# A change to a kernel

A Trainium2 kernel in Tile for eight cores. Each change is traced through the code before it is run; then its result is given, and at the end why.

## The inputs

From the reference program:

~~~python
D_MODEL = 2048
BATCH = 1
SEQ = 256
DEPTH = 1
N_META = 16
HEAD_DIM = 128
FOX_HEADS = 8
SB_HEADS = 8
FOX_WIDTH = FOX_HEADS * HEAD_DIM
SB_WIDTH = SB_HEADS * HEAD_DIM
D_FF = 5632
Q_BLOCK = 128
RMS_EPS = 1e-6
FFN_RESIDUAL_WEIGHT = 0.5
FORGET_BIAS_INIT = 3.0
IN_SIZES = [FOX_WIDTH, FOX_WIDTH, FOX_WIDTH, FOX_HEADS,
            SB_WIDTH, SB_WIDTH, SB_WIDTH,
            D_MODEL, D_MODEL]
IN_PROJ_WIDTH = sum(IN_SIZES)
IN_SPLIT_POINTS = [int(v) for v in np.cumsum(IN_SIZES)[:-1]]
kernel_name = "hybrid_fox_stickbreak_macaron"
_drawn_inputs = setup_float32
def setup_float32(seed: int = 0) -> dict:
    key = jax.random.key(0)
    ks = jax.random.split(key, 20)
    f32 = jnp.float32
    nrm = lambda k, shape, fan_in: jax.random.normal(k, shape, f32) * (fan_in ** -0.5)
    gain = lambda k, shape: 1.0 + 0.02 * jax.random.normal(k, shape, f32)
    return {
        "x": jax.random.normal(ks[0], (BATCH, SEQ, D_MODEL), f32),
        "meta_tokens": jax.random.normal(ks[1], (N_META, D_MODEL), f32),
        "ffn1_norm": gain(ks[2], (DEPTH, D_MODEL)),
        "ffn1_w_gate": nrm(ks[3], (DEPTH, D_MODEL, D_FF), D_MODEL),
        "ffn1_w_up": nrm(ks[4], (DEPTH, D_MODEL, D_FF), D_MODEL),
        "ffn1_w_down": nrm(ks[5], (DEPTH, D_FF, D_MODEL), D_FF),
        "mix_norm": gain(ks[6], (DEPTH, D_MODEL)),
        "w_in": nrm(ks[7], (DEPTH, D_MODEL, IN_PROJ_WIDTH), D_MODEL),
        "b_forget": FORGET_BIAS_INIT + 0.1 * jax.random.normal(ks[8], (DEPTH, FOX_HEADS), f32),
        "fox_q_norm": gain(ks[9], (DEPTH, FOX_HEADS, HEAD_DIM)),
        "fox_k_norm": gain(ks[10], (DEPTH, FOX_HEADS, HEAD_DIM)),
        "w_branch_fox": nrm(ks[11], (DEPTH, FOX_WIDTH, D_MODEL), FOX_WIDTH),
        "w_branch_sb": nrm(ks[12], (DEPTH, SB_WIDTH, D_MODEL), SB_WIDTH),
        "w_out": nrm(ks[13], (DEPTH, D_MODEL, D_MODEL), D_MODEL),
        "ffn2_norm": gain(ks[14], (DEPTH, D_MODEL)),
        "ffn2_w_gate": nrm(ks[15], (DEPTH, D_MODEL, D_FF), D_MODEL),
        "ffn2_w_up": nrm(ks[16], (DEPTH, D_MODEL, D_FF), D_MODEL),
        "ffn2_w_down": nrm(ks[17], (DEPTH, D_FF, D_MODEL), D_FF),
    }
def setup_float32(seed=0):
    import zlib
    import numpy as np
    out = dict(_drawn_inputs(seed))
    spreads = {}
    factors = {'ffn1_norm': 6.221,
     'mix_norm': 5.869,
     'b_forget': 19.374,
     'fox_q_norm': 8.0,
     'fox_k_norm': 8.0,
     'ffn2_norm': 7.493}
    for name, (base, spread) in spreads.items():
        noise = np.random.default_rng([zlib.crc32(name.encode()), seed]).standard_normal(out[name].shape)
        drawn = base * np.exp(spread * noise) if base else spread * noise
        out[name] = __import__('jax').numpy.asarray(drawn.astype(out[name].dtype))
    for name, factor in factors.items():
        out[name] = (out[name] * factor).astype(out[name].dtype)
    return out
def setup_inputs():
    return {k: jnp.asarray(v).astype(jnp.bfloat16) for k, v in setup_float32(0).items()}
~~~

## The kernel

This version passes the check below. Lines that stand in the diff are not repeated here, as marked.

~~~python
import concourse.bass as bass
import concourse.tile as tile
from concourse import mybir
BF = mybir.dt.bfloat16
F32 = mybir.dt.float32
I32 = mybir.dt.int32
ACT = mybir.ActivationFunctionType
OP = mybir.AluOpType
AX = mybir.AxisListType
ALL = ("core_a", "core_b", "hbm")
EPS = 1e-6
L = 272
NEG = -1.0e30
SCALE = 128 ** -0.5
def input_shard_spec():
    d2 = (None, None, ALL)
    d1 = (None, ALL)
    return {
        "ffn1_w_gate": d2, "ffn1_w_up": d2, "ffn1_w_down": d2,
        "ffn2_w_gate": d2, "ffn2_w_up": d2, "ffn2_w_down": d2,
        "w_branch_fox": d2, "w_branch_sb": d2, "w_out": d2,
        "mix_norm": d1, "ffn2_norm": d1, "b_forget": d1,
        "fox_q_norm": (None, ALL, None), "fox_k_norm": (None, ALL, None),
    }
def kernel(tc, ins, outs):
    nc = tc.nc
    pid = nc.sync.partition_id()
    pida = nc.scalar.partition_id()
    with tc.sbuf_pool(name="sb", bufs=1) as sp, tc.psum_pool(name="ps", bufs=8) as pp:
        shared = {}
        def sh(name, shape):
            shared[name] = sp.tile(shape, BF, name=name)
            return shared[name]
        ha = sh("ha", [128, 8, 2 * L])
        hb = sh("hb", [128, 8, 2 * L])
        hc = sh("hc", [128, 8, L])
        hd = sh("hd", [128, 4, L])
        hA = sh("hA", [128, 8, L])
        hB = sh("hB", [128, 8, L])
        oA = sh("oA", [128, 8, 256])
        oB = sh("oB", [128, 8, 256])
        xg = sh("xg", [128, 16, L])
        pr1 = sp.tile([128, 8, 3], F32, name="pr1")
        pr2 = sp.tile([128, 8, 2], F32, name="pr2")
        aps = [t[:] for t in shared.values()] + [pr1[:], pr2[:]]
        with tc.collective(replica_groups=[list(range(8))], shared_outs=aps, sems=24) as cc:
            with tc.manual_schedule():
                body(tc, nc, ins, outs, sp, pp, cc, pid, pida, shared, pr1, pr2)
def body(tc, nc, ins, outs, sp, pp, cc, pid, pida, S, pr1, pr2):
    V, A, P, G = nc.vector, nc.scalar, nc.tensor, nc.gpsimd
    ha, hb, hc, hd, hA, hB, oA, oB, xg = (S[n] for n in ("ha", "hb", "hc", "hd", "hA", "hB", "oA", "oB", "xg"))
    sems = list(cc.sems)
    def t(shape, dt, name, tag=None, bufs=None):
        kw = {}
        if tag:
            kw["tag"] = tag
        if bufs:
            kw["bufs"] = bufs
        return sp.tile(shape, dt, name=name, **kw)
    cnt = [0]
    def bank(dt=F32):
        cnt[0] += 1
        return pp.tile([128, 512 if dt == F32 else 1024], dt, name=f"pb{cnt[0]}", tag="bank")
    loads = []
    def load(dst, src, depth=4):
        i = nc.sync.dma_start(out=dst, in_=src)
        if len(loads) >= depth:
            tc.add_manual_dep(i.ins, loads[-depth].ins.name,
                              mybir.DependencyInfo(mybir.DependencyClass.Sync, mybir.DependencyReason.DATA),
                              reason="bound the loads in flight")
        loads.append(i)
        return i
    def bcast(dst, src, pat, sizes=None):
        s = sems.pop(0)
        kw = {"sizes": sizes} if sizes else {}
        inc = cc.remote_dma_broadcast_einops(dst, src, remote_sem=s, repeat=pat, **kw)
        return lambda: cc.wait_inc(s, inc, acquire=[dst])
    x = ins["x"]
    xv = x[0, :, :].rearrange("(t p) f -> p t f", p=128)
    xt = t([128, 2, 2048], BF, "xt", "x8")
# ... lines 81 to 89 stand in the diff
    onesb = t([128, 128], BF, "onesb")
    mfox = t([128, 128], F32, "mfox")
    msb = t([128, 128], BF, "msb")
    for idt in (ident, identf):
        G.memset(idt[:], 0.0)
        G.affine_select(out=idt[:], in_=idt[:], compare_op=OP.not_equal, fill=1.0, base=0, pattern=[[-1, 128]], channel_multiplier=1)
    V.memset(onesf[:], 1.0)
    V.memset(onesb[:], 1.0)
    G.memset(mfox[:], 0.0)
# ... lines 99 to 120 stand in the diff
        for w in w2:
            G.tensor_copy(w[:, :, 448:512], w[:, :, 896:960])
    def down_load(p):
        w = ins[f"{p}_w_down"][0, :, :].rearrange("(r q) n -> q r n", q=704)
        wr = ins[f"{p}_w_down"][0, :, :].rearrange("(r q) n -> r q n", q=704)
# ... lines 126 to 151 stand in the diff
    pmv = pm[:, 0:288].rearrange("p (k c) -> p k c", c=18)
# ... lines 153 to 159 stand in the diff
                P.transpose(px[:, k * 256 + tt * 128:k * 256 + tt * 128 + 128], xt[:, tt, (q * 4 + k) * 128:(q * 4 + k + 1) * 128], ident[:])
        for k in range(4):
            kk = q * 4 + k
            if k % 2 == 0:
# ... lines 164 to 175 stand in the diff
        t1 = t([128, n], F32, name + "t1", "nrt1%d" % n)
        if pre is not None:
            V.tensor_scalar(xe[:], src, pre, EPS, op0=OP.mult, op1=OP.add)
            src = xe[:]
        V.tensor_scalar(ti[:], src.bitcast(I32), 1, None, op0=OP.logical_shift_right)
        V.tensor_scalar(dst.bitcast(I32), ti[:], -1.0, float(0x5F3759DF), op0=OP.mult, op1=OP.add)
        for _ in range(3):
            V.tensor_tensor(t1[:], dst, dst, op=OP.mult)
# ... lines 184 to 241 stand in the diff
            for j in range(2):
                for r in range(8):
                    out.append((base + j, r, h[:, r, j * n:(j + 1) * n]))
        for r in range(8):
            out.append((4, r, hc[:, r, 0:n]))
# ... lines 247 to 258 stand in the diff
    V.tensor_scalar(gq[:, 0:2], sm[:, 0:2], 0.5, None, op0=OP.mult)
    V.tensor_tensor(gq[:, 2:3], sm[:, 4:5], sm[:, 5:6], op=OP.mult)
    V.tensor_scalar(gq[:, 3:4], sm[:, 6:7], -1.0, None, op0=OP.mult)
    pr = bank(BF)
    for m in range(2):
        P.transpose(pr[:, m * 272:m * 272 + 16], xmo[:, m * 128:(m + 1) * 128], ident[0:16, 0:16])
        for tt in range(2):
            P.transpose(pr[:, m * 272 + 16 + tt * 128:m * 272 + 144 + tt * 128], xo[:, tt, m * 128:(m + 1) * 128], ident[:])
    xres = t([128, 2, L], F32, "xres", "xres")
    xresg = t([128, 2, L], F32, "xresg", "hg")
    for m in range(2):
# ... lines 270 to 472 stand in the diff
        o = (oA, oB)[i]
        for s in range(2):
            for m in range(2):
                for r in range(8):
                    P.matmul(pb[s][:, m * 128:(m + 1) * 128], lhsT=wbr[s][:, r, m * 128:(m + 1) * 128], rhs=o[:, r, s * 128:(s + 1) * 128], start=r == 0, stop=r == 7)
        ms_ = t([128, 2, 128], BF, f"ms{i}", f"snd{i}")
        ta = t([128, 2, 128], F32, f"ta{i}", "inc0")
        tb = t([128, 2, 128], F32, f"tb{i}", "inc1")
        V.tensor_tensor(ta[:], pb[0][:, 0:256].rearrange("p (a b) -> p a b", a=2), sig[0][:, :, i * 128:(i + 1) * 128], op=OP.mult)
        V.tensor_tensor(tb[:], pb[1][:, 0:256].rearrange("p (a b) -> p a b", a=2), sig[1][:, :, i * 128:(i + 1) * 128], op=OP.mult)
        V.tensor_tensor(ms_[:], ta[:], tb[:], op=OP.add)
        waits.append(bcast(mg[i].rearrange("p r (a b) -> p r a b", a=2), ms_[:], "R p a b -> S p R a b"))
    for w in waits:
        w()
    pair_up(w2b)
    h2res = t([128, 2, 256], F32, "h2res", "tgt")
    xgf = xg[:].rearrange("p a b -> p (a b)")
    h2 = [xgf[:, i * 2048:(i + 1) * 2048].rearrange("p (r j f) -> p r j f", r=8, j=2) for i in range(2)]
    h2both = xgf[:, 0:4096].rearrange("p (h r j f) -> p r j h f", h=2, r=8, j=2)
    sqh2 = t([128, 2, 256], BF, "sqh2", "sqh")
    waits = []
    for i in range(2):
        po = bank()
        for m in range(2):
            for kk in range(16):
                r, j = kk // 2, kk % 2
                P.matmul(po[:, m * 128:(m + 1) * 128], lhsT=wo[:, kk, m * 128:(m + 1) * 128], rhs=mg[i][:, r, j * 128:(j + 1) * 128], start=kk == 0, stop=kk == 15)
        h2s = t([128, 2, 128], BF, f"h2s{i}", f"snd{i}")
        c0 = 16 + i * 128
        for m in range(2):
            V.scalar_tensor_tensor(h2s[:, m, :], po[:, m * 128:(m + 1) * 128], sm[:, 2 + m:3 + m], h1g[:, m, c0:c0 + 128], op0=OP.mult, op1=OP.add)
        waits.append(bcast(h2[i], h2s[:], "R p j f -> S p R j f"))
        V.tensor_tensor(h2res[:, :, i * 128:(i + 1) * 128], po[:, 0:256].rearrange("p (a b) -> p a b", a=2), h1res[:, :, c0:c0 + 128], op=OP.add)
        A.activation(sqh2[:, :, i * 128:(i + 1) * 128], h2res[:, :, i * 128:(i + 1) * 128], ACT.Square)
    pq = bank()
    for i in range(2):
        for m in range(2):
            P.matmul(pq[:, i:i + 1], lhsT=sqh2[:, m, i * 128:(i + 1) * 128], rhs=onesb[:, 0:1], start=m == 0, stop=m == 1)
    sown2 = t([128, 2], F32, "sown2")
    V.tensor_copy(sown2[:], pq[:, 0:2])
# ... lines 513 to 527 stand in the diff
        for m in range(2):
            P.transpose(pr_[:, m * 128:(m + 1) * 128], h2res[:, m, i * 128:(i + 1) * 128], identf[:])
        A.copy(res[:, i, :], pr_[:, 0:256])
    HT = hid_tiles(256)
    out = outs[0]
    for i in range(2):
        pd = bank()
        for q, (wt, r, ap) in enumerate(HT):
            P.matmul(pd[:, 0:256], lhsT=ap[:, i * 128:(i + 1) * 128], rhs=wd2[wt][:, r, :], start=q == 0, stop=q == 43)
        fo = t([128, 256], BF, f"fo{i}", f"snd{i}")
        V.scalar_tensor_tensor(fo[:], pd[:, 0:256], 0.5, res[:, i, :], op0=OP.mult, op1=OP.add)
        fin = (oA, oB)[i]
        bcast(fin[:], fo[:], "R p f -> S p R f")()
        nc.sync.dma_start(out=out[0, i * 128:(i + 1) * 128, :].rearrange("p (r f) -> p r f", r=8), in_=fin[:])
~~~

## The check

Each version is built for the chip and then run in the instruction-level simulator with its race detector on. The run must end, and the outputs must be finite and agree with the reference within bounds. A version can fail by a data race, a semaphore race, a deadlock, NaN or inf, wrong values, a read of memory that it has not written, or a refusal by the build. The simulator fills memory that was never written with NaN and refuses most reads of bytes that still belong to an earlier tile. Tile gives a tile its slot at its first write; tiles of one tag take their slots in the order in which the code first writes them, while other ready work may be reordered; a deadlock over slots is found when the kernel is built.

## Change 1, to the kernel above

~~~diff
--- before.py
+++ after.py
@@ -81,9 +81,14 @@
     xm = t([32, 2048], BF, "xm", "w4")
     nc.sync.dma_start(out=xm[0:16, :], in_=ins["meta_tokens"][:, :])
     nc.scalar.dma_start(out=xm[16:17, :], in_=ins["ffn1_norm"][:, :])
+    w1 = []
     for c in range(4):
-        e = nc.sync if c % 2 == 0 else nc.scalar
-        e.dma_start(out=xt[:, :, c * 512:(c + 1) * 512], in_=xv[:, :, c * 512:(c + 1) * 512])
+        (nc.sync if c else nc.scalar).dma_start(out=xt[:, :, c * 512:(c + 1) * 512], in_=xv[:, :, c * 512:(c + 1) * 512])
+        w = t([128, 4, 2, 256], BF, f"ffn1w1{c}", f"w1{c}")
+        for s, nm in enumerate(("ffn1_w_gate", "ffn1_w_up")):
+            nc.sync.dma_start(out=w[:, :, s, :], in_=ins[nm][0, c * 512:(c + 1) * 512, 0:256].rearrange("(k p) n -> p k n", p=128))
+        w1.append([w[:, k, :, :] for k in range(4)])
+    w1 = [k for c in w1 for k in c]
     ident = t([128, 128], BF, "ident")
     identf = t([128, 128], F32, "identf")
     onesf = t([128, 128], F32, "onesf")
@@ -99,22 +104,24 @@
     G.affine_select(out=mfox[:], in_=mfox[:], compare_op=OP.is_ge, fill=NEG, base=0, pattern=[[-1, 128]], channel_multiplier=1)
     G.memset(msb[:], 0.0)
     G.affine_select(out=msb[:], in_=msb[:], compare_op=OP.is_gt, fill=NEG, base=0, pattern=[[-1, 128]], channel_multiplier=1)
-    def gu1_load(p, tag):
-        wg, wu = ins[f"{p}_w_gate"], ins[f"{p}_w_up"]
+    def gu1_load(p):
         w1 = []
-        for c in range(4):
-            w = t([128, 4, 2, 256], BF, f"{p}w1{c}", f"{tag}{c}")
-            for s, src in enumerate((wg, wu)):
-                load(w[:, :, s, :], src[0, c * 512:(c + 1) * 512, 0:256].rearrange("(k p) n -> p k n", p=128))
-            w1.append(w)
+        for c in range(2):
+            w = t([128, 8, 2, 256], BF, f"{p}w1{c}", f"wqk{c}")
+            for h in range(2):
+                for s, nm in enumerate((f"{p}_w_gate", f"{p}_w_up")):
+                    r0 = c * 1024 + h * 512
+                    load(w[:, 4 * h:4 * h + 4, s, :], ins[nm][0, r0:r0 + 512, 0:256].rearrange("(k p) n -> p k n", p=128))
+            w1 += [w[:, k, :, :] for k in range(8)]
         return w1
     def gu2_load(p):
-        wg, wu = ins[f"{p}_w_gate"], ins[f"{p}_w_up"]
         w2 = []
         for c in range(4):
             w = t([128, 4, 960], BF, f"{p}w2{c}", f"w2{c}")
-            for s, src in enumerate((wg, wu)):
-                load(w[:, :, s * 512:s * 512 + 448], src[0, c * 512:(c + 1) * 512, 256:704].rearrange("(k p) n -> p k n", p=128))
+            for h in range(2):
+                for s, nm in enumerate((f"{p}_w_gate", f"{p}_w_up")):
+                    r0 = c * 512 + h * 256
+                    load(w[:, 2 * h:2 * h + 2, s * 512:s * 512 + 448], ins[nm][0, r0:r0 + 256, 256:704].rearrange("(k p) n -> p k n", p=128))
             w2.append(w)
         return w2
     def pair_up(w2):
@@ -126,26 +133,16 @@
         tiles = []
         for j in range(5):
             d = t([128, 8, 256], BF, f"{p}wd{j}", f"wd{j}")
-            load(d[:], w[j * 128:(j + 1) * 128, :, :])
+            for h in range(2):
+                load(d[:, 4 * h:4 * h + 4, :], w[j * 128:(j + 1) * 128, 4 * h:4 * h + 4, :])
             tiles.append(d)
         d = t([128, 4, 256], BF, f"{p}wdr", "wdr")
         for r in range(8):
-            load(d[r * 16:(r + 1) * 16, :, :], wr[r, 640:704, :].rearrange("(c p) n -> p c n", p=16), depth=8)
+            G.dma_start(out=d[r * 16:(r + 1) * 16, :, :], in_=wr[r, 640:704, :].rearrange("(c p) n -> p c n", p=16))
         tiles.append(d)
         return tiles
-    w1 = gu1_load("ffn1", "w1")
     w2 = gu2_load("ffn1")
     pair_up(w2)
-    xo = t([128, 2, 256], BF, "xo")
-    xmo = t([16, 256], BF, "xmo")
-    A.dma_start(out=xo[:], in_=xv[:, :, bass.ds(pida * 256, 256)])
-    A.dma_start(out=xmo[:], in_=ins["meta_tokens"][:, bass.ds(pida * 256, 256)])
-    small = t([128, 8], BF, "small")
-    A.dma_start(out=small[:, 0:2], in_=ins["mix_norm"][:, :].rearrange("a (m p) -> (a p) m", p=128))
-    A.dma_start(out=small[:, 2:4], in_=ins["ffn2_norm"][:, :].rearrange("a (m p) -> (a p) m", p=128))
-    A.dma_start(out=small[:, 4:5], in_=ins["fox_q_norm"][0, :, :].rearrange("a p -> p a"))
-    A.dma_start(out=small[:, 5:6], in_=ins["fox_k_norm"][0, :, :].rearrange("a p -> p a"))
-    A.dma_start(out=small[:, 6:7], in_=ins["b_forget"][:, :].broadcast_to([128, 1]))
     pm = bank(BF)
     for k in range(16):
         P.transpose(pm[:, 18 * k:18 * k + 17], xm[0:17, k * 128:(k + 1) * 128], ident[0:17, 0:17])
@@ -153,7 +150,9 @@
     g1 = t([128, 16], F32, "g1")
     V.tensor_copy(g1[:], pmv[:, :, 16])
     V.tensor_tensor(xg[:, :, 0:16], pmv[:, :, 0:16], g1[:].rearrange("p (k a) -> p k a", a=1).broadcast_to([128, 16, 16]), op=OP.mult)
-    for q in range(4):
+    S1c = t([128, 2, 4], F32, "S1c")
+    junk = oA[:].rearrange("p r f -> p (r f)")
+    def xpose(q):
         px = bank(BF)
         for k in range(4):
             for tt in range(2):
@@ -164,12 +163,9 @@
                 V.tensor_scalar(xg[:, kk, 16:L], px[:, k * 256:k * 256 + 256], g1[:, kk:kk + 1], None, op0=OP.mult)
             else:
                 A.activation(xg[:, kk, 16:L], px[:, k * 256:k * 256 + 256], ACT.Copy, scale=g1[:, kk:kk + 1])
-    S1 = t([128, 4], F32, "S1")
-    V.memset(S1[:], 1.0)
-    junk = oA[:].rearrange("p r f -> p (r f)")
-    for tt in range(2):
-        A.activation(junk, xt[:, tt, :], ACT.Square, accum_out=S1[:, tt:tt + 1])
-    A.activation(junk[0:16, :], xm[0:16, :], ACT.Square, accum_out=S1[0:16, 2:3])
+    def xsquare(q):
+        for tt in range(2):
+            A.activation(junk[:, 0:512], xt[:, tt, q * 512:(q + 1) * 512], ACT.Square, accum_out=S1c[:, tt, q:q + 1])
     def rsqrt(dst, src, n, name, pre=None):
         xe = t([128, n], F32, name + "xe", "nrxe%d" % n)
         ti = t([128, n], I32, name + "ti", "nrti%d" % n)
@@ -184,58 +180,67 @@
             V.scalar_tensor_tensor(t1[:], t1[:], -0.5, src, op0=OP.mult, op1=OP.mult)
             V.scalar_tensor_tensor(dst, t1[:], 1.5, dst, op0=OP.add, op1=OP.mult)
         return src
-    def spread(r, cols, name, width):
-        ps = bank()
+    def diags(r, cols, name):
+        out = []
         for i, (c, off, n) in enumerate(cols):
             d = t([128, 128], F32, f"{name}d{i}", f"diag{i}")
             V.tensor_scalar(d[:, 0:n], identf[:, 0:n], r[:, c:c + 1], None, op0=OP.mult)
-            P.matmul(ps[:, off:off + n], lhsT=onesf[:], rhs=d[:, 0:n], start=True, stop=True)
+            out.append((d, off, n))
+        return out
+    def spread(ds, name, width, places=None):
+        ps = None if places else bank()
         rb = t([128, width], F32, name, "rb", bufs=2)
-        A.copy(rb[:], ps[:, 0:width])
+        for i, (d, off, n) in enumerate(ds):
+            dst = places[i][:, 0:n] if places else ps[:, off:off + n]
+            P.matmul(dst, lhsT=onesf[:], rhs=d[:, 0:n], start=True, stop=True)
+            if places:
+                A.copy(rb[:, off:off + n], dst)
+        if not places:
+            A.copy(rb[:], ps[:, 0:width])
         return rb
     own = [t([128, 2, L], BF, "own0"), t([128, 2, L], BF, "own1"), t([128, L], BF, "own2"), t([64, L], BF, "own3")]
     def glu(dst, pg, pu, rbg, rbu, np_, n, name):
         tg = t([128, L], F32, name + "tg", "tg", bufs=2)
-        sg = t([128, L], BF, name + "sg", "sg", bufs=2)
-        vu = t([128, L], BF, name + "vu", "vu", bufs=2)
+        vu = t([128, L], F32, name + "vu", "vu", bufs=2)
         V.tensor_tensor(tg[0:np_, 0:n], pg, rbg, op=OP.mult)
-        A.activation(sg[0:np_, 0:n], tg[0:np_, 0:n], ACT.Silu)
+        A.activation(tg[0:np_, 0:n], tg[0:np_, 0:n], ACT.Silu)
         V.tensor_tensor(vu[0:np_, 0:n], pu, rbu, op=OP.mult)
-        V.tensor_tensor(dst, sg[0:np_, 0:n], vu[0:np_, 0:n], op=OP.mult)
-    def ffn_gu(p, w1, w2, rhs1, rhs2, n, get_rb):
-        waits = []
+        V.tensor_tensor(dst, tg[0:np_, 0:n], vu[0:np_, 0:n], op=OP.mult)
+    def ffn_gu(p, w1, w2, pass1, rhs, n, get_rb):
         b1 = [bank() for _ in range(4)]
-        for off, wd, rf in rhs1:
-            for k in range(16):
-                for j in range(2):
-                    for s in range(2):
-                        P.matmul(b1[2 * j + s][:, off:off + wd], lhsT=w1[k // 4][:, k % 4, s, j * 128:(j + 1) * 128], rhs=rf(k), start=k == 0, stop=k == 15)
-        rb = get_rb()
-        for j in range(2):
-            glu(own[0][:, j, 0:n], b1[2 * j][:, 0:n], b1[2 * j + 1][:, 0:n], rb[:, 0:n], rb[:, 0:n], 128, n, f"{p}a{j}")
+        def step1(k, off, wd, ap):
+            for j in range(2):
+                for s in range(2):
+                    P.matmul(b1[2 * j + s][:, off:off + wd], lhsT=w1[k][:, s, j * 128:(j + 1) * 128], rhs=ap, start=k == 0, stop=k == 15)
+        pass1(step1)
         b2 = [bank() for _ in range(4)]
+        rb = None
         for k in range(16):
             for j in range(2):
                 for s in range(2):
-                    for off, wd, ap in rhs2(k):
-                        P.matmul(b2[2 * j + s][:, off:off + wd], lhsT=w2[k // 4][:, k % 4, s * 512 + j * 128:s * 512 + (j + 1) * 128], rhs=ap, start=k == 0, stop=k == 15)
-        ov = own[0][:, :, 0:n]
-        waits.append(bcast(ha[:, :, 0:2 * n].rearrange("p r (j f) -> p r j f", j=2), ov, "R p j f -> S p R j f"))
+                    P.matmul(b2[2 * j + s][:, 0:n], lhsT=w2[k // 4][:, k % 4, s * 512 + j * 128:s * 512 + (j + 1) * 128], rhs=rhs(k), start=k == 0, stop=k == 15)
+            if k == 5:
+                rb = get_rb([b[:, 272:512] for b in b1])
+                for j in range(2):
+                    glu(own[0][:, j, 0:n], b1[2 * j][:, 0:n], b1[2 * j + 1][:, 0:n], rb[:, 0:n], rb[:, 0:n], 128, n, f"{p}a{j}")
+        w_a = bcast(ha[:, :, 0:2 * n].rearrange("p r (j f) -> p r j f", j=2), own[0][:, :, 0:n], "R p j f -> S p R j f")
         for j in range(2):
             glu(own[1][:, j, 0:n], b2[2 * j][:, 0:n], b2[2 * j + 1][:, 0:n], rb[:, 0:n], rb[:, 0:n], 128, n, f"{p}b{j}")
+        w_b = bcast(hb[:, :, 0:2 * n].rearrange("p r (j f) -> p r j f", j=2), own[1][:, :, 0:n], "R p j f -> S p R j f")
+        w_a()
         b3 = [bank() for _ in range(3)]
         for k in range(16):
-            w = w2[k // 4][:, k % 4, :]
-            for i, lt in enumerate((w[:, 256:384], w[:, 768:896], w[:, 384:512])):
-                for off, wd, ap in rhs2(k):
-                    P.matmul(b3[i][:, off:off + wd], lhsT=lt, rhs=ap, start=k == 0, stop=k == 15)
-        waits.append(bcast(hb[:, :, 0:2 * n].rearrange("p r (j f) -> p r j f", j=2), own[1][:, :, 0:n], "R p j f -> S p R j f"))
+            P.matmul(b3[2][:, 0:n], lhsT=w2[k // 4][:, k % 4, 384:512], rhs=rhs(k), start=k == 0, stop=k == 15)
+        glu(own[3][:, 0:n], b3[2][0:64, 0:n], b3[2][64:128, 0:n], rb[0:64, 0:n], rb[64:128, 0:n], 64, n, f"{p}d")
+        w_d = bcast(hd[:, :, 0:n], own[3][:, 0:n], "R (c p) f -> S (R p) c f", {"p": 16})
+        for i in range(2):
+            for k in range(16):
+                P.matmul(b3[i][:, 0:n], lhsT=w2[k // 4][:, k % 4, 256 + 512 * i:384 + 512 * i], rhs=rhs(k), start=k == 0, stop=k == 15)
+        w_b()
         glu(own[2][:, 0:n], b3[0][:, 0:n], b3[1][:, 0:n], rb[:, 0:n], rb[:, 0:n], 128, n, f"{p}c")
-        waits.append(bcast(hc[:, :, 0:n], own[2][:, 0:n], "R p f -> S p R f"))
-        glu(own[3][:, 0:n], b3[2][0:64, 0:n], b3[2][64:128, 0:n], rb[0:64, 0:n], rb[64:128, 0:n], 64, n, f"{p}d")
-        waits.append(bcast(hd[:, :, 0:n], own[3][:, 0:n], "R (c p) f -> S (R p) c f", {"p": 16}))
-        for w in waits:
-            w()
+        w_c = bcast(hc[:, :, 0:n], own[2][:, 0:n], "R p f -> S p R f")
+        w_d()
+        w_c()
     def hid_tiles(n):
         out = []
         for h, base in ((ha, 0), (hb, 2)):
@@ -247,12 +252,37 @@
         for c in range(4):
             out.append((5, c, hd[:, c, 0:n]))
         return out
-    def rb1f():
-        r1 = t([128, 4], F32, "r1")
+    S1 = t([128, 4], F32, "S1")
+    V.memset(S1[:], 1.0)
+    r1 = t([128, 4], F32, "r1")
+    d1 = []
+    def ffn1_pass1(step):
+        xpose(0)
+        xpose(1)
+        xsquare(0)
+        for q in range(4):
+            for k in range(4):
+                step(q * 4 + k, 0, L, xg[:, q * 4 + k, :])
+            if q < 2:
+                xpose(q + 2)
+                xsquare(q + 1)
+        xsquare(3)
+        A.activation(oB[0:16, :, :].rearrange("p r f -> p (r f)"), xm[0:16, :], ACT.Square, accum_out=S1[0:16, 2:3])
+        V.tensor_reduce(S1[:, 0:2], S1c[:], axis=AX.X, op=OP.add)
         rsqrt(r1[:, 0:3], S1[:, 0:3], 3, "n1", pre=1.0 / 2048)
-        return spread(r1, [(0, 16, 128), (1, 144, 128), (2, 0, 16)], "rb1", L)
+        d1.extend(diags(r1, [(0, 16, 128), (1, 144, 128), (2, 0, 16)], "rb1"))
     wd1 = down_load("ffn1")
-    ffn_gu("ffn1", w1, w2, [(0, L, lambda k: xg[:, k, :])], lambda k: [(0, L, xg[:, k, :])], L, rb1f)
+    xo = t([128, 2, 256], BF, "xo")
+    xmo = t([16, 256], BF, "xmo")
+    nc.sync.dma_start(out=xo[:], in_=xv[:, :, bass.ds(pid * 256, 256)])
+    nc.sync.dma_start(out=xmo[:], in_=ins["meta_tokens"][:, bass.ds(pid * 256, 256)])
+    small = t([128, 8], BF, "small")
+    nc.sync.dma_start(out=small[:, 0:2], in_=ins["mix_norm"][:, :].rearrange("a (m p) -> (a p) m", p=128))
+    nc.sync.dma_start(out=small[:, 2:4], in_=ins["ffn2_norm"][:, :].rearrange("a (m p) -> (a p) m", p=128))
+    nc.sync.dma_start(out=small[:, 4:5], in_=ins["fox_q_norm"][0, :, :].rearrange("a p -> p a"))
+    nc.sync.dma_start(out=small[:, 5:6], in_=ins["fox_k_norm"][0, :, :].rearrange("a p -> p a"))
+    nc.sync.dma_start(out=small[:, 6:7], in_=ins["b_forget"][:, :].broadcast_to([128, 1]))
+    ffn_gu("ffn1", w1, w2, ffn1_pass1, lambda k: xg[:, k, :], L, lambda pl: spread(d1, "rb1", L, pl))
     sm = t([128, 8], F32, "sm")
     V.tensor_copy(sm[:, 0:7], small[:, 0:7])
     gq = t([128, 4], F32, "gq")
@@ -270,203 +300,245 @@
         A.copy(xres[:, m, :], pr[:, m * 272:(m + 1) * 272])
         A.activation(xresg[:, m, :], pr[:, m * 272:(m + 1) * 272], ACT.Copy, scale=sm[:, m:m + 1])
     wi = ins["w_in"][0, :, :].rearrange("(r m p) n -> p m r n", m=2, p=128)
-    wqk = [[t([128, 4, 6, 128], BF, f"wqk{m}{h}", f"wqk{2 * m + h}") for h in range(2)] for m in range(2)]
+    wqk = [t([128, 8, 6, 128], BF, f"wqk{m}", f"wqk{m}") for m in range(2)]
     wgt = [[t([128, 8, 256], BF, f"wgt{m}{i}", f"w1{2 * m + i}") for i in range(2)] for m in range(2)]
     wf = t([128, 2, 8, 1], BF, "wf")
     offs = (0, 1024, 3080, 4104, 2048, 5128)
     for m in range(2):
-        for h in range(2):
-            for i, o in enumerate(offs):
-                load(wqk[m][h][:, :, i, :], wi[:, m, 4 * h:4 * h + 4, bass.ds(pid * 128 + o, 128)])
+        for i, o in enumerate(offs):
+            load(wqk[m][:, :, i, :], wi[:, m, :, bass.ds(pid * 128 + o, 128)])
         load(wf[:, m, :, :], wi[:, m, :, bass.ds(pid + 3072, 1)])
-    for m in range(2):
-        for i, o in enumerate((6152, 8200)):
-            load(wgt[m][i][:], wi[:, m, :, bass.ds(pid * 256 + o, 256)])
+    for i, o in enumerate((6152, 8200)):
+        for m in range(2):
+            for h in range(2):
+                load(wgt[m][i][:, 4 * h:4 * h + 4, :], wi[:, m, 4 * h:4 * h + 4, bass.ds(pid * 256 + o, 256)])
     wbr = [t([128, 8, 256], BF, f"wbr{i}", ("w4", "w4b")[i]) for i in range(2)]
     for i, nm in enumerate(("w_branch_fox", "w_branch_sb")):
-        load(wbr[i][:], ins[nm][0, :, :].rearrange("(r p) n -> p r n", p=128))
+        v = ins[nm][0, :, :].rearrange("(r p) n -> p r n", p=128)
+        for h in range(2):
+            load(wbr[i][:, 4 * h:4 * h + 4, :], v[:, 4 * h:4 * h + 4, :])
     wo = t([128, 16, 256], BF, "wo", "x8")
-    load(wo[:], ins["w_out"][0, :, :].rearrange("(k p) n -> p k n", p=128))
+    for h in range(4):
+        load(wo[:, 4 * h:4 * h + 4, :], ins["w_out"][0, h * 512:(h + 1) * 512, :].rearrange("(k p) n -> p k n", p=128))
+    w1b = gu1_load("ffn2")
     w2b = gu2_load("ffn2")
-    w1b = gu1_load("ffn2", "wqk")
-    wd2 = down_load("ffn2")
     hs = t([128, 2, L], BF, "hs")
     h1res = t([128, 2, L], F32, "h1res")
     sqh = t([128, 2, L], BF, "sqh", "sqh")
     HT = hid_tiles(L)
-    waits = []
+    w_h = []
     for m in range(2):
         pd = bank()
         for i, (wt, r, ap) in enumerate(HT):
             P.matmul(pd[:, 0:L], lhsT=wd1[wt][:, r, m * 128:(m + 1) * 128], rhs=ap, start=i == 0, stop=i == 43)
         V.scalar_tensor_tensor(hs[:, m, :], pd[:, 0:L], gq[:, m:m + 1], xresg[:, m, :], op0=OP.mult, op1=OP.add)
-        waits.append(bcast((hA, hB)[m][:], hs[:, m, :], "R p f -> S p R f"))
+        w_h.append(bcast((hA, hB)[m][:], hs[:, m, :], "R p f -> S p R f"))
         V.scalar_tensor_tensor(h1res[:, m, :], pd[:, 0:L], 0.5, xres[:, m, :], op0=OP.mult, op1=OP.add)
         A.activation(sqh[:, m, :], h1res[:, m, :], ACT.Square)
+        if m == 1:
+            w_h[0]()
     kt = [(0, 128), (128, 128), (256, 16)]
+    QT = [(16, 144), (144, 272)]
+    wff = t([128, 2, 8], F32, "wff")
+    V.tensor_copy(wff[:], wf[:, :, :, 0])
+    h1g = t([128, 2, L], F32, "h1g", "hg")
+    bq = [bank() for _ in range(6)]
     pq = bank()
     sown = t([128, 4], F32, "sown")
     V.memset(sown[:], 256.0)
-    for i, (o, n) in enumerate(kt):
-        for m in range(2):
-            P.matmul(pq[0:n, i:i + 1], lhsT=sqh[:, m, o:o + n], rhs=onesb[:, 0:1], start=m == 0, stop=m == 1)
-    V.tensor_copy(sown[:, 0:2], pq[:, 0:2])
-    V.tensor_copy(sown[0:16, 2:3], pq[0:16, 2:3])
-    waits.append(bcast(pr1[:], sown[:, 0:3], "R p f -> S p R f"))
-    for w in waits:
-        w()
-    h1g = t([128, 2, L], F32, "h1g", "hg")
+    facc = t([128, L], F32, "facc", "facc")
+    ftmp = t([128, L], F32, "ftmp", "inc0")
+    def facc_add(m, r):
+        h = (hA, hB)[m]
+        if m == 0 and r == 0:
+            G.tensor_scalar(facc[:], h[:, r, :], wff[:, m, r:r + 1], None, op0=OP.mult)
+        else:
+            G.tensor_scalar(ftmp[:], h[:, r, :], wff[:, m, r:r + 1], None, op0=OP.mult)
+            G.tensor_tensor(facc[:], facc[:], ftmp[:], op=OP.add)
+    def cmm(m, r, i):
+        P.matmul(bq[i][:, 0:L], lhsT=wqk[m][:, r, i, :], rhs=(hA, hB)[m][:, r, :], start=m == 0 and r == 0, stop=m == 1 and r == 7)
+    for r in range(8):
+        for i in range(6):
+            cmm(0, r, i)
+        if r == 2:
+            for i, (o, n) in enumerate(kt):
+                for m in range(2):
+                    P.matmul(pq[0:n, i:i + 1], lhsT=sqh[:, m, o:o + n], rhs=onesb[:, 0:1], start=m == 0, stop=m == 1)
+            V.tensor_copy(sown[:, 0:2], pq[:, 0:2])
+            V.tensor_copy(sown[0:16, 2:3], pq[0:16, 2:3])
+            w_s = bcast(pr1[:], sown[:, 0:3], "R p f -> S p R f")
+            w_h[1]()
+            w_s()
+    shA = t([128, 128], F32, "shA")
+    shB = t([128, 128], F32, "shB")
+    for sh_, base in ((shA, -16), (shB, 112)):
+        G.memset(sh_[:], 0.0)
+        G.affine_select(out=sh_[:], in_=sh_[:], compare_op=OP.not_equal, fill=1.0, base=base, pattern=[[-1, 128]], channel_multiplier=1)
+    for m in range(2):
+        for r in range(8):
+            facc_add(m, r)
     for m in range(2):
         G.tensor_scalar(h1g[:, m, :], h1res[:, m, :], sm[:, 2 + m:3 + m], None, op0=OP.mult)
-    wff = t([128, 2, 8], F32, "wff")
-    V.tensor_copy(wff[:], wf[:, :, :, 0])
-    bq = [bank() for _ in range(6)]
-    facc = t([128, L], F32, "facc", "facc")
-    for m, h in enumerate((hA, hB)):
-        for r in range(8):
-            for i in range(6):
-                P.matmul(bq[i][:, 0:L], lhsT=wqk[m][r // 4][:, r % 4, i, :], rhs=h[:, r, :], start=m == 0 and r == 0, stop=m == 1 and r == 7)
-            if m == 0 and r == 0:
-                V.tensor_scalar(facc[:], h[:, r, :], wff[:, m, r:r + 1], None, op0=OP.mult)
-            else:
-                V.scalar_tensor_tensor(facc[:], h[:, r, :], wff[:, m, r:r + 1], facc[:], op0=OP.mult, op1=OP.add)
-        if m == 0:
-            ssum = t([128, 4], F32, "ssum")
-            V.tensor_reduce(ssum[:, 0:3], pr1[:].rearrange("p r c -> p c r"), axis=AX.X, op=OP.add)
-            ms2 = t([128, 4], F32, "ms2")
-            r2 = t([128, 4], F32, "r2")
-            V.tensor_scalar(ms2[:, 0:3], ssum[:, 0:3], 1.0 / 2048, EPS, op0=OP.mult, op1=OP.add)
-            rsqrt(r2[:, 0:3], ms2[:, 0:3], 3, "n2")
-    rb2 = spread(r2, [(0, 0, 128), (1, 128, 128), (2, 256, 16)], "rb2", L)
+    ssum = t([128, 4], F32, "ssum")
+    ms2 = t([128, 4], F32, "ms2")
+    r2 = t([128, 4], F32, "r2")
+    V.tensor_reduce(ssum[:, 0:3], pr1[:].rearrange("p r c -> p c r"), axis=AX.X, op=OP.add)
+    V.tensor_scalar(ms2[:, 0:3], ssum[:, 0:3], 1.0 / 2048, EPS, op0=OP.mult, op1=OP.add)
+    rsqrt(r2[:, 0:3], ms2[:, 0:3], 3, "n2")
+    d2 = diags(r2, [(0, 0, 128), (1, 128, 128), (2, 256, 16)], "rb2")
     sqq = t([128, 2, L], BF, "sqq", "sqh")
     qf = t([128, L], BF, "qf")
     kf = t([128, L], BF, "kf")
     qs = t([128, L], BF, "qs")
     ks = t([128, L], BF, "ks")
     vT = [t([128, L], BF, f"vT{i}") for i in range(2)]
-    A.activation(sqq[:, 0, :], bq[0][:, 0:L], ACT.Square)
-    A.activation(sqq[:, 1, :], bq[1][:, 0:L], ACT.Square)
-    V.scalar_tensor_tensor(qs[:], bq[2][:, 0:L], SCALE, rb2[:], op0=OP.mult, op1=OP.mult)
-    V.tensor_tensor(ks[:], bq[3][:, 0:L], rb2[:], op=OP.mult)
-    A.activation(qf[:], bq[0][:, 0:L], ACT.Copy, scale=gq[:, 2:3])
-    pf = bank()
-    P.matmul(pf[:, 0:1], lhsT=sqq[:, 0, 16:144], rhs=onesb[:, 0:1], start=True, stop=True)
-    P.matmul(pf[:, 1:2], lhsT=sqq[:, 0, 144:272], rhs=onesb[:, 0:1], start=True, stop=True)
-    for i, (o, n) in enumerate(kt):
-        P.matmul(pf[0:n, 2 + i:3 + i], lhsT=sqq[:, 1, o:o + n], rhs=onesb[:, 0:1], start=True, stop=True)
-    pff = bank()
-    P.matmul(pff[:, 0:L], lhsT=onesf[:], rhs=facc[:], start=True, stop=True)
-    pe = bank()
+    mse = t([128, 8], F32, "mse")
     sff = t([128, 8], F32, "sff")
     ff = t([128, 8], F32, "ff")
+    for r in range(8):
+        cmm(1, r, 0)
+    A.activation(sqq[:, 0, :], bq[0][:, 0:L], ACT.Square)
+    for r in range(8):
+        cmm(1, r, 1)
+    A.activation(sqq[:, 1, :], bq[1][:, 0:L], ACT.Square)
+    rb2 = spread(d2, "rb2", L)
+    A.activation(qf[:], bq[0][:, 0:L], ACT.Copy, scale=gq[:, 2:3])
+    P.matmul(pq[:, 8:9], lhsT=shA[:], rhs=ms2[:, 0:1], start=True, stop=False)
+    P.matmul(pq[:, 8:9], lhsT=shB[:], rhs=ms2[:, 1:2], start=False, stop=True)
+    P.matmul(pq[:, 9:10], lhsT=shA[:], rhs=ms2[:, 1:2], start=True, stop=False)
+    P.matmul(pq[:, 9:10], lhsT=shB[:], rhs=ms2[:, 2:3], start=False, stop=True)
     V.memset(sff[:], 1.0)
-    shA = t([128, 128], F32, "shA")
-    shB = t([128, 128], F32, "shB")
-    for sh_, base in ((shA, -16), (shB, 112)):
-        G.memset(sh_[:], 0.0)
-        G.affine_select(out=sh_[:], in_=sh_[:], compare_op=OP.not_equal, fill=1.0, base=base, pattern=[[-1, 128]], channel_multiplier=1)
-    V.memset(ms2[16:128, 2:3] if False else ms2[:, 3:4], 0.0)
-    P.matmul(pe[:, 0:1], lhsT=shA[:], rhs=ms2[:, 0:1], start=True, stop=False)
-    P.matmul(pe[:, 0:1], lhsT=shB[:], rhs=ms2[:, 1:2], start=False, stop=True)
-    P.matmul(pe[:, 1:2], lhsT=shA[:], rhs=ms2[:, 1:2], start=True, stop=False)
-    P.matmul(pe[:, 1:2], lhsT=shB[:], rhs=ms2[:, 2:3], start=False, stop=True)
-    mse = t([128, 8], F32, "mse")
-    V.tensor_copy(mse[:, 0:2], pe[:, 0:2])
-    V.tensor_copy(mse[:, 2:5], ms2[:, 0:3])
-    V.tensor_scalar(mse[:, 0:5], mse[:, 0:5], EPS, None, op0=OP.mult)
-    V.scalar_tensor_tensor(sff[:, 0:4], pf[:, 0:4], 1.0 / 128, mse[:, 0:4], op0=OP.mult, op1=OP.add)
-    V.scalar_tensor_tensor(sff[0:16, 4:5], pf[0:16, 4:5], 1.0 / 128, mse[0:16, 4:5], op0=OP.mult, op1=OP.add)
+    V.tensor_scalar(mse[:, 0:2], pq[:, 8:10], EPS, None, op0=OP.mult)
+    V.tensor_scalar(mse[:, 2:5], ms2[:, 0:3], EPS, None, op0=OP.mult)
+    for r in range(8):
+        cmm(1, r, 2)
+    P.matmul(pq[:, 16:17], lhsT=sqq[:, 0, 16:144], rhs=onesb[:, 0:1], start=True, stop=True)
+    P.matmul(pq[:, 17:18], lhsT=sqq[:, 0, 144:272], rhs=onesb[:, 0:1], start=True, stop=True)
+    for i, (o, n) in enumerate(kt):
+        P.matmul(pq[0:n, 18 + i:19 + i], lhsT=sqq[:, 1, o:o + n], rhs=onesb[:, 0:1], start=True, stop=True)
+    V.scalar_tensor_tensor(qs[:], bq[2][:, 0:L], SCALE, rb2[:], op0=OP.mult, op1=OP.mult)
+    for r in range(8):
+        cmm(1, r, 3)
+    V.scalar_tensor_tensor(sff[:, 0:4], pq[:, 16:20], 1.0 / 128, mse[:, 0:4], op0=OP.mult, op1=OP.add)
+    V.scalar_tensor_tensor(sff[0:16, 4:5], pq[0:16, 20:21], 1.0 / 128, mse[0:16, 4:5], op0=OP.mult, op1=OP.add)
     rsqrt(ff[:, 0:5], sff[:, 0:5], 5, "n3")
+    d3 = diags(ff, [(2, 0, 128), (3, 128, 128), (4, 256, 16)], "fkb")
+    V.tensor_tensor(ks[:], bq[3][:, 0:L], rb2[:], op=OP.mult)
     V.tensor_scalar(ff[:, 0:2], ff[:, 0:2], SCALE, None, op0=OP.mult)
-    fkb = spread(ff, [(2, 0, 128), (3, 128, 128), (4, 256, 16)], "fkb", L)
-    V.tensor_tensor(kf[:], bq[1][:, 0:L], fkb[:], op=OP.mult)
-    V.tensor_tensor(vT[0][:], bq[4][:, 0:L], rb2[:], op=OP.mult)
-    V.tensor_tensor(vT[1][:], bq[5][:, 0:L], rb2[:], op=OP.mult)
-    fl = t([128, L], F32, "fl", "facc")
-    V.tensor_tensor(fl[:], pff[:, 0:L], rb2[:], op=OP.mult)
+    for r in range(8):
+        cmm(1, r, 4)
+    P.matmul(pq[:, 128:128 + L], lhsT=onesf[:], rhs=facc[:], start=True, stop=True)
+    fl = t([128, L], F32, "fl", "vu", bufs=2)
+    V.tensor_tensor(fl[:], pq[:, 128:128 + L], rb2[:], op=OP.mult)
     spf = t([128, L], F32, "spf", "spz0")
     A.activation(spf[:], fl[:], ACT.Softplus, scale=-1.0, bias=gq[:, 3:4])
     D = t([128, L], F32, "D")
     V.tensor_tensor_scan(D[:], spf[:], spf[:], 0.0, op0=OP.add, op1=OP.bypass)
     Dm = [t([128, L], F32, f"Dm{i}") for i in range(2)]
-    QT = [(16, 144), (144, 272)]
     for i, (o, nk) in enumerate(QT):
+        G.tensor_tensor(Dm[i][:, o:o + 128], D[:, o:o + 128], mfox[:], op=OP.add)
         G.tensor_copy(Dm[i][:, 0:o], D[:, 0:o])
-        G.tensor_tensor(Dm[i][:, o:o + 128], D[:, o:o + 128], mfox[:], op=OP.add)
+    fkb = spread(d3, "fkb", L)
+    V.tensor_tensor(kf[:], bq[1][:, 0:L], fkb[:], op=OP.mult)
+    for r in range(8):
+        cmm(1, r, 5)
+    pz, pl = bank(), bank()
+    zo = (0, 144)
+    for i, (o, nk) in enumerate(QT):
+        c = zo[i]
+        P.matmul(pz[:, c:c + nk], lhsT=qs[:, o:o + 128], rhs=ks[:, 0:nk], start=True, stop=False)
+        P.matmul(pz[:, c + o:c + o + 128], lhsT=ident[:], rhs=msb[:], start=False, stop=True)
+    for i, (o, nk) in enumerate(QT):
+        P.matmul(pl[:, zo[i]:zo[i] + nk], lhsT=qf[:, o:o + 128], rhs=kf[:, 0:nk], start=True, stop=True)
+    spz = []
+    for i, (o, nk) in enumerate(QT):
+        s = t([128, L], F32, f"spz{i}", f"spz{i}")
+        A.activation(s[:, 0:nk], pz[:, zo[i]:zo[i] + nk], ACT.Softplus)
+        spz.append(s)
+    Vt = [t([128, 3, 128], BF, f"V{i}") for i in range(2)]
+    V.tensor_tensor(vT[0][:], bq[4][:, 0:L], rb2[:], op=OP.mult)
     sig = [t([128, 2, 256], BF, f"sig{i}") for i in range(2)]
-    for i in range(2):
-        pg = bank()
-        for m2 in range(2):
-            for kk in range(16):
-                m, r = kk // 8, kk % 8
-                P.matmul(pg[:, m2 * 256:(m2 + 1) * 256], lhsT=wgt[m][i][:, r, m2 * 128:(m2 + 1) * 128], rhs=(hA, hB)[m][:, r, 16:L], start=kk == 0, stop=kk == 15)
+    def gate_mm(i, m2, pg):
+        for kk in range(16):
+            m, r = kk // 8, kk % 8
+            P.matmul(pg[:, m2 * 256:(m2 + 1) * 256], lhsT=wgt[m][i][:, r, m2 * 128:(m2 + 1) * 128], rhs=(hA, hB)[m][:, r, 16:L], start=kk == 0, stop=kk == 15)
+    def gate_out(i, pg):
         tgt = t([128, 2, 256], F32, f"tgt{i}", "tgt")
         for m2 in range(2):
             V.tensor_tensor(tgt[:, m2, :], pg[:, m2 * 256:(m2 + 1) * 256], rb2[:, 16:L], op=OP.mult)
         A.activation(sig[i][:], tgt[:], ACT.Tanh, scale=0.5)
         G.tensor_scalar(sig[i][:], sig[i][:], 0.5, 0.5, op0=OP.mult, op1=OP.add)
-    pz = []
-    for i, (o, nk) in enumerate(QT):
-        b = bank()
-        P.matmul(b[:, 0:nk], lhsT=qs[:, o:o + 128], rhs=ks[:, 0:nk], start=True, stop=False)
-        P.matmul(b[:, o:o + 128], lhsT=ident[:], rhs=msb[:], start=False, stop=True)
-        pz.append(b)
-    pl = []
-    for i, (o, nk) in enumerate(QT):
-        b = bank()
-        P.matmul(b[:, 0:nk], lhsT=qf[:, o:o + 128], rhs=kf[:, 0:nk], start=True, stop=True)
-        pl.append(b)
-    Vt = [t([128, 3, 128], BF, f"V{i}") for i in range(2)]
-    for i in range(2):
+    def fox(i):
+        o, nk = QT[i]
+        T = t([128, L], F32, f"T{i}", "tg", bufs=2)
+        V.scalar_tensor_tensor(T[:, 0:nk], pl[:, zo[i]:zo[i] + nk], ff[:, i:i + 1], Dm[i][:, 0:nk], op0=OP.mult, op1=OP.add)
+        mx = t([128, 1], F32, f"mx{i}")
+        V.tensor_reduce(mx[:], T[:, 0:nk], axis=AX.X, op=OP.max, negate=True)
+        e = t([128, L], BF, f"e{i}", f"e{i}")
+        sm_ = t([128, 1], F32, f"sme{i}")
+        A.activation(e[:, 0:nk], T[:, 0:nk], ACT.Exp, bias=mx[:, 0:1], accum_out=sm_[:])
+        return e, sm_
+    def sb(i):
+        o, nk = QT[i]
+        inc = t([128, L], F32, f"inc{i}", f"inc{i}")
+        V.tensor_tensor_scan(inc[:, 0:nk][:, ::-1], spz[i][:, 0:nk][:, ::-1], spz[i][:, 0:nk][:, ::-1], 0.0, op0=OP.add, op1=OP.bypass)
+        V.tensor_tensor(inc[:, 0:nk], pz[:, zo[i]:zo[i] + nk], inc[:, 0:nk], op=OP.subtract)
+        w = t([128, L], BF, f"w{i}", f"w{i}")
+        A.activation(w[:, 0:nk], inc[:, 0:nk], ACT.Exp)
+        return w
+    def fnorm(i, e, sm_):
+        nk = QT[i][1]
+        rs = t([128, 1], F32, f"rs{i}")
+        V.reciprocal(rs[:], sm_[:])
+        pn = t([128, L], BF, f"pn{i}", f"pn{i}")
+        V.tensor_scalar(pn[:, 0:nk], e[:, 0:nk], rs[:, 0:1], None, op0=OP.mult)
+        return pn
+    def vtrans(i):
         pv = bank(BF)
         for j, (o, n) in enumerate(kt):
             P.transpose(pv[0:n, j * 128:(j + 1) * 128], vT[i][:, o:o + n], ident[:])
         A.copy(Vt[i][:, 0:2, :], pv[:, 0:256].rearrange("p (a b) -> p a b", a=2))
         A.copy(Vt[i][0:16, 2, :], pv[0:16, 256:384])
-    spz = []
-    for i, (o, nk) in enumerate(QT):
-        s = t([128, L], F32, f"spz{i}", f"spz{i}")
-        A.activation(s[:, 0:nk], pz[i][:, 0:nk], ACT.Softplus)
-        spz.append(s)
-    PW = [[None, None], [None, None]]
-    for i, (o, nk) in enumerate(QT):
-        T = t([128, L], F32, f"T{i}", "tg", bufs=2)
-        V.scalar_tensor_tensor(T[:, 0:nk], pl[i][:, 0:nk], ff[:, i:i + 1], Dm[i][:, 0:nk], op0=OP.mult, op1=OP.add)
-        mx = t([128, 1], F32, f"mx{i}")
-        V.tensor_reduce(mx[:], T[:, 0:nk], axis=AX.X, op=OP.max, negate=True)
-        e = t([128, L], BF, f"e{i}", f"e{i}")
-        sm_ = t([128, 1], F32, f"sme{i}")
-        A.activation(e[:, 0:nk], T[:, 0:nk], ACT.Exp, bias=mx[:, 0:1], accum_out=sm_[:])
-        inc = t([128, L], F32, f"inc{i}", f"inc{i}")
-        V.tensor_tensor_scan(inc[:, 0:nk][:, ::-1], spz[i][:, 0:nk][:, ::-1], spz[i][:, 0:nk][:, ::-1], 0.0, op0=OP.add, op1=OP.bypass)
-        V.tensor_tensor(inc[:, 0:nk], pz[i][:, 0:nk], inc[:, 0:nk], op=OP.subtract)
-        w = t([128, L], BF, f"w{i}", f"w{i}")
-        A.activation(w[:, 0:nk], inc[:, 0:nk], ACT.Exp)
-        rs = t([128, 1], F32, f"rs{i}")
-        V.reciprocal(rs[:], sm_[:])
-        pn = t([128, L], BF, f"pn{i}", f"pn{i}")
-        V.tensor_scalar(pn[:, 0:nk], e[:, 0:nk], rs[:, 0:1], None, op0=OP.mult)
-        PW[i] = [pn, w]
-    osend = []
-    waits = []
-    for i, (o, nk) in enumerate(QT):
-        po = bank()
+    w_o = []
+    def attend(i, ws):
+        o, nk = QT[i]
+        po, pt = bank(), bank(BF)
         os_ = t([128, 2, 128], BF, f"os{i}", f"snd{i}")
         kts = [(a, min(n, nk - a)) for a, n in kt if a < nk]
-        pt = bank(BF)
+        nf = len(kts) - 1
         pT = t([128, 2, 3, 128], BF, f"pT{i}")
-        for hd_ in range(2):
+        for h in (1, 0):
             for j, (a, n) in enumerate(kts):
-                P.transpose(pt[0:n, hd_ * 384 + j * 128:hd_ * 384 + (j + 1) * 128], PW[i][hd_][:, a:a + n], ident[:])
+                P.transpose(pt[0:n, h * 384 + j * 128:h * 384 + (j + 1) * 128], ws[h][:, a:a + n], ident[:])
+            cp = V.tensor_copy if h else A.copy
+            cp(pT[:, h, 0:nf, :], pt[:, h * 384:h * 384 + nf * 128].rearrange("p (a b) -> p a b", a=nf))
+            cp(pT[0:16, h, nf, :], pt[0:16, h * 384 + nf * 128:h * 384 + nf * 128 + 128])
+        for h in (1, 0):
             for j, (a, n) in enumerate(kts):
-                V.tensor_copy(pT[0:n, hd_, j, :], pt[0:n, hd_ * 384 + j * 128:hd_ * 384 + (j + 1) * 128])
-            for j, (a, n) in enumerate(kts):
-                P.matmul(po[:, hd_ * 128:(hd_ + 1) * 128], lhsT=Vt[hd_][0:n, j, :], rhs=pT[0:n, hd_, j, :], start=j == 0, stop=j == len(kts) - 1)
+                P.matmul(po[:, h * 128:(h + 1) * 128], lhsT=Vt[h][0:n, a // 128, :], rhs=pT[0:n, h, j, :], start=j == 0, stop=j == len(kts) - 1)
         A.copy(os_[:], po[:, 0:256].rearrange("p (a b) -> p a b", a=2))
-        waits.append(bcast((oA, oB)[i][:].rearrange("p r (a b) -> p r a b", a=2), os_[:], "R p a b -> S p R a b"))
-    for w in waits:
-        w()
-    mg = [hA[:, :, 0:256], hB[:, :, 0:256]]
+        w_o.append(bcast((oA, oB)[i][:].rearrange("p r (a b) -> p r a b", a=2), os_[:], "R p a b -> S p R a b"))
+    pgF, pgS = bank(), bank()
+    gate_mm(0, 0, pgF)
+    w0 = sb(0)
+    e0 = fox(0)
+    vtrans(0)
+    V.tensor_tensor(vT[1][:], bq[5][:, 0:L], rb2[:], op=OP.mult)
+    vtrans(1)
+    gate_mm(0, 1, pgF)
+    w1_ = sb(1)
+    p0 = fnorm(0, *e0)
+    e1 = fox(1)
+    attend(0, (p0, w0))
+    gate_mm(1, 0, pgS)
+    p1 = fnorm(1, *e1)
+    attend(1, (p1, w1_))
+    w_o[0]()
+    w_o[1]()
+    gate_out(0, pgF)
+    gate_mm(1, 1, pgS)
+    gate_out(1, pgS)
+    mg = [ha[:, :, 0:256], hb[:, :, 0:256]]
     waits = []
     for i in range(2):
         pb = [bank(), bank()]
@@ -513,15 +585,18 @@
     waits.append(bcast(pr2[:], sown2[:], "R p f -> S p R f"))
     for w in waits:
         w()
-    def rb3f():
+    wd2 = down_load("ffn2")
+    def ffn2_pass1(step):
+        for i in range(2):
+            for k in range(16):
+                step(k, i * 128, 128, h2[i][:, k // 2, k % 2, :])
         s3 = t([128, 2], F32, "s3")
         V.tensor_reduce(s3[:], pr2[:].rearrange("p r c -> p c r"), axis=AX.X, op=OP.add)
         r3 = t([128, 2], F32, "r3")
         rsqrt(r3[:], s3[:], 2, "n4", pre=1.0 / 2048)
-        return spread(r3, [(0, 0, 128), (1, 128, 128)], "rb3", 256)
-    hk = lambda i, k: h2[i][:, k // 2, k % 2, :]
-    ffn_gu("ffn2", w1b, w2b, [(0, 128, lambda k: hk(0, k)), (128, 128, lambda k: hk(1, k))],
-           lambda k: [(0, 256, h2both[:, k // 2, k % 2, :, :])], 256, rb3f)
+        d4.extend(diags(r3, [(0, 0, 128), (1, 128, 128)], "rb3"))
+    d4 = []
+    ffn_gu("ffn2", w1b, w2b, ffn2_pass1, lambda k: h2both[:, k // 2, k % 2, :, :], 256, lambda pl: spread(d4, "rb3", 256, pl))
     res = t([128, 2, 256], F32, "res", "xres")
     for i in range(2):
         pr_ = bank()
~~~

### Trace

1. Hunks in order.
- Prologue: the `ffn1` `w1` loads move here, four `[128,4,2,256]` tiles on tags `w10..w13`, flattened to 16 APs; only `c == 0` of `xt` goes on scalar.
- `gu1_load`: two `[128,8,2,256]` tiles on `wqk0/1`; `gu2_load` splits each load in two.
- `down_load`: halves; the `wdr` pieces go on `G.dma_start`. The `xo`, `xmo`, `small` loads move to sync with `pid`.
- `xpose`, `xsquare`, `S1c`: x work is split by chunk; the `xm` square goes into `oB`.
- `diags`/`spread`: split; `places` puts the broadcast in spare `b1` columns. `glu` drops `sg`; `vu` is F32.
- `ffn_gu`: `rb` at `k == 5`; `b3[2]` first; waits moved.
- `ffn1_pass1`; weights `wqk` as two tiles; split loads; `w1b` before `w2b`.
- Mixer: `facc` on GpSimd, small sums all in `pq`, `pz`/`pl` one bank each, `attend`, `mg` in `ha/hb`.
- FFN2: `wd2` loaded late, `ffn2_pass1`, `d4`.

2. Prologue. `w[:, k, :, :]` gives `[128,2,256]`, and `w1[k][:, s, j*128:...]` gives `[128,128]`. k=0 is c=0 rows 0..127; k=7 is c=1, k index 3, rows 896..1023; k=15 is rows 1920..2047. For `ffn2`, `w1 += [w[:, k, :, :] for k in range(8)]`: h=1 writes k 4..7 from `r0 = c*1024 + 512`. Right.

3. Tag sizes. Old `wqk` was 4 × 6144 B, now 2 × 12288 B, equal at 24576. `sg` gave up 2×544 B, `vu` grew by 2×544 B. `S1c` is small. `w1b` at 8192 B fits under 12288. No real growth.

4. FFN1 pass 1, PE order: `xpose(0)`, `xpose(1)`, steps 0..3, `xpose(2)`, steps 4..7, `xpose(3)`, steps 8..15. Each `xg[:, q*4+k, :]` is written before its step; columns 0:16 come from `pm`. Squares run for q=0,1,2 in the loop, then `xsquare(3)`, so all eight `S1c` columns exist before `tensor_reduce(S1[:, 0:2], S1c[:])`, which gives `[128,2]` in F32. `V.memset(S1[:], 1.0)` is before both writes. Rows 16.. of column 2 hold 1.0, finite.

5. PSUM slots in FFN1: `pm`, px0, px1, four `b1`, px2 make 8; px3 takes the slot of `pm`, freed by the vector reads of `pmv`. Then `b2` needs 4 beside `b1`: 8 in all, with every px freed by xg writes. `b3` (3) needs slots of `b1`, whose last readers are the `glu` calls coded at k=5. Those need only `rb`, whose matmuls go into `b1` itself. No cycle.

6. Do the `rb` matmuls damage `b1`? `b[:, 272:512]`, n up to 128, columns 272..399, with start=True. The Trainium skill's PSUM page says a first matmul clears bits over the bank, not data. `b1` sums at 0:272 ended at k=15, so nothing accumulates there later. The `b2` groups open at k=5 lie in other banks. The three copies cover rb columns 16:144, 144:272 and 0:16, all of L. For FFN2, 0:128 and 128:256.

7. `ffn_gu` lines: `b3[i]` uses `256 + 512*i`: 256:384 gate, 768:896 up; `b3[2]` 384:512 holds gate and the paired copy. Every core issues send a, send b, then `w_a()`; send d, then `w_b()`; send c, then `w_d()`, `w_c()`. Each wait follows its own send in code on all cores: no ring. Semaphores: 4+2+1+2+2+2+1+4+2 = 20 of 24, each used once.

8. Junk writes in `oA`/`oB`: can a peer's attention output arrive first? The squares feed `S1c`/`S1`, `r1`, `rb`, `own`, and so the sends that peers need before any attention send. Ordered by data, `oB` included.

9. Sync queue: `wqk`, `wgt` (free after pass 1), `wbr` (`w4` free after the `xm` square), `wo` (`x8` free after `xsquare(3)`), then `w1b`, which waits for the last `cmm`. `w2b` waits behind it. Before the change the w1b wait also stood ahead of the hs sends in code; no weight needed for `cmm` stands behind it. `wd2` now comes after the `pr2` wait, with `wd` tiles long free. `pid` belongs to sync, matching `nc.sync.dma_start(out=xo[:]`. The GpSimd pieces neither cast nor transpose, and write 8×16 partitions of `wdr`.

10. Mixer banks: `bq` 6, `pq` 7, `rb2` spread 8; both `pd` are freed by vector reads. `fkb` reuses a slot after the `rb2` copy. Before `pz`, `pl`: bq0..3 are read out; live are bq4, bq5, `pz`, `pl`. Then `pgF`, `pv`; after `vT[1]`, bq5 goes. `attend` adds `po`, `pt`, plus `pgS`: within 8.

11. `pq` shared by several groups: 0:3, 8:10, 16:21, 128:400. The two-matmul sums at column 8 run back to back, then column 9; no start=True falls inside a pair. V reads `pq[:, 16:20]`, all 128 rows written (columns 18, 19 have n=128); column 20 is read on 0:16 only. Concurrent PE writes and V reads of one bank are serialised within a tensor by Tile.

12. `pz`: group 0 at 0:144, mask at 16:144; group 1 at 144:416, mask at 288:416. Group 0 is complete before group 1 clears bits. `bq[i]` groups stay open from `cmm(0,0,i)` to `cmm(1,7,i)`, each alone in its bank; `pq` sums at r=2 are elsewhere.

13. Availability: `w_h[0]()` precedes `cmm(0, ...)`; `w_h[1]()` and `w_s()` precede `cmm(1, ...)` and `pr1`. `facc_add` reads SBUF only, legal for GpSimd; the first trip initialises `facc`. `ftmp` on `inc0` is released before `sb(0)`. `d2` diagonals are consumed by `spread(d2)` in code before `d3` takes `diag0..2`. `ff[:, 0:2]` scaling leaves columns 2..4 alone. `fl` uses a free `vu` slot; `spf` is read by the D scan before `spz0`.

14. `attend`: i=0, nk=144, kts (0,128),(128,16), nf=1; i=1, nk=272, nf=2. Copies fill slices 0..nf-1 on 128 rows and slice nf on 0:16, just what the matmuls read. `Vt[h][0:n, a // 128, :]` matches.

15. `mg` in `ha/hb`: are a peer's FFN1 reads done? They finish before its second hs send, awaited through `w_h[1]()`. FFN2 sends into `ha/hb` come after both `h2` waits, and a peer sends h2 only after its `wo` matmuls for that half. Late gate reads of `hA/hB` now meet no remote write. Closed by the changed `mg` line.

16. FFN2: `step(k, i*128, 128, ...)` finishes half 0 over k before half 1 starts in the bank. `d4 = []` is bound before `ffn_gu` runs. `rb3` takes a slot after `gate_out` has read `rb2`.

17. No fault was met. The riskiest new access is the remote merge write into `ha/hb`, closed by `w_h[1]()` before and the `h2` waits after; next is the `rb` matmul in `b1`, closed by the finished groups. Code behind the unseen send helper is a small remainder. The forecast is a pass.

Verdict before the run: it passes the check (chance of passing: 84 in 100).

### Result

The version passed the check.

## Why change 1 passed

A near version failed with a data race:

~~~text
concourse.bass_interp.WorkerRaceCondition: Worker process crashed during simulation: 1 (exit code 1), 2 (exit code 1), 3 (exit code 1), 4 (exit code 1), 5 (exit code 1), 6 (exit code 1), 7 (exit code 1), 8 (exit code 1)
Worker 1 raised bass_rust.RaceCondition: Multi-core race on hA_108: prior op issued by core 0, current op issued by core 2 (detected on core 0)
WRITE(hA_108) without proper synchronization with prior op READ(hA_108) which is core 0 PE instruction #1030, but this WRITE is only synchronized with core 0 PE instructions through #968.
[cut]
~~~

From that version to this one:

~~~diff
--- before.py
+++ after.py
@@ -539,5 +539,5 @@
     gate_mm(1, 1, pgS)
     gate_out(1, pgS)
-    mg = [hA[:, :, 0:256], hB[:, :, 0:256]]
+    mg = [ha[:, :, 0:256], hb[:, :, 0:256]]
     waits = []
     for i in range(2):
~~~

The easiest place to break is the merge broadcast. This change moves `gate_mm(1, 0, pgS)` and `gate_mm(1, 1, pgS)` behind `attend(0, ...)`, and both read `(hA, hB)[m][:, r, 16:L]`. A peer builds its first merge slice from `oA` and its own gates. The call `w_o[1]()` stands ahead of it but does not hold it, because such a wait runs nothing on an engine and delays later accesses to the buffer it acquires, here `oB`, which the first merge slice does not touch. So arrival of core 0's `oA` slice vouches only for core 0's PE work up to `attend(0, ...)`, not for the later gate matmuls.

The near version sent merges into `hA` and `hB`. Its message fits: core 2's WRITE on core 0's `hA_108` is ordered with PE only through #968, while the READ is #1030. The message does not name the read's line, but after `attend(0, ...)` the only PE reads of `hA` ahead of the merge are those of `gate_mm(1, 0, pgS)` and `gate_mm(1, 1, pgS)`.

`mg = [ha[:, :, 0:256], hb[:, :, 0:256]]` removes the conflict. The last earlier readers of `ha`/`hb` are the FFN1 down matmuls. They precede attention on each core's PE, whose matmuls complete in program order by the Trainium skill's TensorE page, so the `oA` arrivals cover them for the merge into `ha`, and the `oB` arrivals for the merge into `hb`. FFN2 sends return to `ha`/`hb` only after both `h2` halves, which follow the `wo` matmuls.

Before the change all gate matmuls stood ahead of attention, which protected merges into `hA`/`hB`. The deciding rule, that a remote write must be ordered after the receiver's reads, comes from the message.

On a chip. No chip run of this version is shown, and a pass in the simulator leaves that open.

The trace in hindsight. Step 15 decided it: it asked whether peers' FFN1 reads were done and saw that late gate reads of `hA`/`hB` "now meet no remote write". It named `w_h[1]()`; the `oA` and `oB` arrivals, on which the first and the second merge slice depend, give the same order a second time.

Step 4 is false in "Squares run for q=0,1,2 in the loop": `xsquare(0)` stands before the loop, which runs only `xsquare(1)` and `xsquare(2)`. All eight `S1c` columns are still written, so nothing turns on it.

The 20 of 24 semaphores in step 7 recount correctly. The result settles step 17's doubt about the unseen send helper for this simulator run only.

To carry over. When local reads of a remotely written buffer are moved past the send that tells peers they are finished, check that the next remote write goes to a buffer whose last reads still precede that send.
